# A change to a kernel

A Trainium2 kernel in Tile for eight cores. Each change is traced through the code before it is run; then its result is given, and at the end why.

## The inputs

From the reference program:

~~~python
D_MODEL = 1024
BATCH = 1
SEQ = 256
DEPTH = 2
EPS = 1e-6
MIX_DIM = D_MODEL
CONV_DIM = MIX_DIM // 2
CONV_GROUPS = 8
CONV_K = 3
LSTM_HEADS = 4
LSTM_DIM = MIX_DIM - CONV_DIM
LSTM_DH = LSTM_DIM // LSTM_HEADS
CHUNK = 128
OFF_XIN = 0
OFF_B = OFF_XIN + CONV_DIM
OFF_C = OFF_B + CONV_DIM
OFF_Q = OFF_C + CONV_DIM
OFF_K = OFF_Q + LSTM_DIM
OFF_V = OFF_K + LSTM_DIM
OFF_O = OFF_V + LSTM_DIM
OFF_IF = OFF_O + LSTM_DIM
IN_COLS = OFF_IF + 2 * LSTM_HEADS
N_MEM = 256
X_HEADS = 4
X_DH = D_MODEL // X_HEADS
P_HEADS = 8
N_KEYS = 128
N_EXPERTS = N_KEYS * N_KEYS
P_QDIM = 256
P_HALF = P_QDIM // 2
TOPK = 16
PEER_BLOCK = 128
kernel_name = 'hybrid_conv_mlstm_peer_block'
_drawn_inputs = setup_float32
def setup_float32(seed: int = 0) -> dict:
    key = jax.random.key(0)
    ks = jax.random.split(key, 24)
    def nrm(k, shape, scale):
        return jax.random.normal(k, shape, jnp.float32) * scale
    x = nrm(ks[0], (BATCH, SEQ, D_MODEL), 1.0)
    mem = nrm(ks[1], (BATCH, N_MEM, D_MODEL), 1.0)
    g_mix = 1.0 + nrm(ks[2], (DEPTH, D_MODEL), 0.02)
    w_in = nrm(ks[3], (DEPTH, D_MODEL, IN_COLS), D_MODEL ** -0.5)
    b_i = nrm(ks[4], (DEPTH, LSTM_HEADS), 0.1)
    b_f = 3.0 + nrm(ks[5], (DEPTH, LSTM_HEADS), 0.1)
    b_if = jnp.concatenate([b_i, b_f], axis=-1)
    conv_w = nrm(ks[6], (DEPTH, CONV_K, CONV_DIM), CONV_K ** -0.5)
    conv_b = nrm(ks[7], (DEPTH, CONV_DIM), 0.02)
    g_head = 1.0 + nrm(ks[8], (DEPTH, LSTM_DIM), 0.02)
    w_out = nrm(ks[9], (DEPTH, MIX_DIM, D_MODEL), MIX_DIM ** -0.5)
    g_xattn = 1.0 + nrm(ks[10], (DEPTH, D_MODEL), 0.02)
    g_mem = 1.0 + nrm(ks[11], (DEPTH, D_MODEL), 0.02)
    w_xq = nrm(ks[12], (DEPTH, D_MODEL, D_MODEL), D_MODEL ** -0.5)
    w_xk = nrm(ks[13], (DEPTH, D_MODEL, D_MODEL), D_MODEL ** -0.5)
    w_xv = nrm(ks[14], (DEPTH, D_MODEL, D_MODEL), D_MODEL ** -0.5)
    w_xo = nrm(ks[15], (DEPTH, D_MODEL, D_MODEL), D_MODEL ** -0.5)
    g_ffn = 1.0 + nrm(ks[16], (DEPTH, D_MODEL), 0.02)
    w_pq = nrm(ks[17], (DEPTH, D_MODEL, P_HEADS * P_QDIM), D_MODEL ** -0.5)
    sub_keys = nrm(ks[18], (DEPTH, P_HEADS, 2, N_KEYS, P_HALF), P_HALF ** -0.5)
    u_experts = nrm(ks[19], (DEPTH, N_EXPERTS, D_MODEL), D_MODEL ** -0.5)
    v_experts = nrm(ks[20], (DEPTH, N_EXPERTS, D_MODEL), 0.25)
    g_final = 1.0 + nrm(ks[21], (D_MODEL,), 0.02)
    return {'x': x, 'mem': mem, 'g_mix': g_mix, 'w_in': w_in, 'b_if': b_if, 'conv_w': conv_w,
            'conv_b': conv_b, 'g_head': g_head, 'w_out': w_out, 'g_xattn': g_xattn, 'g_mem': g_mem,
            'w_xq': w_xq, 'w_xk': w_xk, 'w_xv': w_xv, 'w_xo': w_xo, 'g_ffn': g_ffn, 'w_pq': w_pq,
            'sub_keys': sub_keys, 'u_experts': u_experts, 'v_experts': v_experts, 'g_final': g_final}
def setup_float32(seed=0):
    import zlib
    import numpy as np
    out = dict(_drawn_inputs(seed))
    spreads = {}
    factors = {'g_xattn': 7.31, 'g_mem': 5.779, 'g_final': 7.542, 'g_ffn': 3.146}
    for name, (base, spread) in spreads.items():
        noise = np.random.default_rng([zlib.crc32(name.encode()), seed]).standard_normal(out[name].shape)
        drawn = base * np.exp(spread * noise) if base else spread * noise
        out[name] = __import__('jax').numpy.asarray(drawn.astype(out[name].dtype))
    for name, factor in factors.items():
        out[name] = (out[name] * factor).astype(out[name].dtype)
    return out
def setup_inputs():
    return {k: jnp.asarray(v).astype(jnp.bfloat16) for k, v in setup_float32(0).items()}
~~~

## The kernel

This version passes the check below. Parts that the changes do not touch are left out, as marked.

~~~python
import concourse.bass as bass
import concourse.tile as tile
from concourse import mybir
ALL = ("core_a", "core_b", "hbm")
PAIR = ("core_a", "core_b")
BF = mybir.dt.bfloat16
F32 = mybir.dt.float32
HF = mybir.dt.float16
U32 = mybir.dt.uint32
I32 = mybir.dt.int32
OP = mybir.AluOpType
AF = mybir.ActivationFunctionType
# ... lines 13 to 15 left out
T = 256
BLOCKS = [(0, 0, 1, 16), (16, 1, 1, 8), (24, 2, 2, 5), (34, 4, 4, 3), (46, 8, 8, 1)]
def input_shard_spec():
    return {
# ... lines 20 to 32 left out
        "w_pq": (None, None, ALL),
        "sub_keys": (None, ALL, None, None, None),
        "u_experts": (None, ALL, None),
        "v_experts": (None, ALL, None),
    }
def kernel(tc, ins, outs):
    nc = tc.nc
    out = outs[0]
    V, S, P, PE, SP = nc.vector, nc.scalar, nc.gpsimd, nc.tensor, nc.sync
# ... lines 42 to 48 stand in the diff
        tc.psum_pool(name="psum", bufs=4) as pp,
        tc.psum_pool(name="ptr", bufs=1) as pt,
        tc.psum_pool(name="pfill", bufs=3) as pfl,
    ):
        def ps(nm="ps"):
            return pp.tile([128, 512], F32, name=nm, tag="ps")
        def psf(nm="psf"):
            return pfl.tile([128, 512], F32, name=nm, tag="fill")
        def ptilef(nm="trf"):
            return pfl.tile([128, 1024], BF, name=nm, tag="fill")
        fillers = []
        def fill(ns):
            while ns > 0 and fillers:
                try:
                    ns -= next(fillers[0])
                except StopIteration:
                    fillers.pop(0)
            if ns > 0:
                warm(ns)
        def finish(gen):
            while gen in fillers:
# ... lines 70 to 76 stand in the diff
            d = SP.dma_start(out=out, in_=in_)
            if len(bulk) >= 3:
                tc.add_manual_dep(d.ins, bulk[-3].ins.name, mybir.DependencyInfo(mybir.DependencyClass.Sync, mybir.DependencyReason.DATA), reason="load pacing")
            bulk.append(d)
            return d
        def ptile(nm="tr", dt=BF):
            return pt.tile([128, 1024], dt, name=nm, tag="tr")
        pid = SP.partition_id()
        head = pid // 2
        pid_pe = PE.partition_id()
# ... lines 87 to 102 stand in the diff
            t = pool.tile([128, 8, n], BF, name=nm, tag=tag or nm)
            step = 8 if n < 256 else 4
            for k in range(0, 8, step):
                load(t[:, k : k + step, :], src[k * 128 : k * 128 + step * 128, :].rearrange("(k p) n -> p k n", p=128))
# ... lines 107 to 144 stand in the diff
        V.memset(ident[:], 0.0)
        P.affine_select(out=ident[:], in_=ident[:], compare_op=OP.not_equal, fill=1.0, base=0, pattern=[[-1, 128]], channel_multiplier=1)
        ident16 = cp.tile([128, 128], HF, name="ident16")
        V.tensor_copy(ident16[:], ident[:])
        identf = cp.tile([128, 128], F32, name="identf")
        V.tensor_copy(identf[:], ident[:])
        onesf = cp.tile([128, 128], F32, name="onesf")
        V.memset(onesf[:], 1.0)
        tri = cp.tile([128, 128], F32, name="tri")
        P.affine_select(out=tri[:], in_=onesf[:], compare_op=OP.is_ge, fill=0.0, base=0, pattern=[[1, 128]], channel_multiplier=-1)
        cmask = cp.tile([128, 128], BF, name="cmask")
        V.memset(cmask[:], 0.0)
        P.affine_select(out=cmask[:], in_=cmask[:], compare_op=OP.is_ge, fill=-1e30, base=0, pattern=[[1, 128]], channel_multiplier=-1)
        ones_bf = cp.tile([128, 128], BF, name="ones_bf")
        V.memset(ones_bf[:], 1.0)
        wide = cp.tile([128, 512], BF, name="wide")
        V.memset(wide[:], 1.0)
        iota_i = cp.tile([128, 256], I32, name="iota_i")
# ... lines 163 to 168 stand in the diff
        code = cp.tile([128, 54], U32, name="code")
# ... lines 170 to 186 stand in the diff
            with tc.collective(replica_groups=GROUPS, shared_outs=[i[0] for i in items], sems=len(items), stream=turn[0] % 4) as cc:
                incs = [cc.remote_dma_broadcast_einops(dst, src, remote_sem=sem, **{kind: pat}) for sem, (dst, src, kind, pat) in zip(cc.sems, items)]
                for sem, inc, item in zip(cc.sems, incs, items):
                    cc.wait_inc(sem, inc, acquire=[item[0]])
        epsc = cp.tile([128, 1], F32, name="epsc")
        V.memset(epsc[:], EPS)
        def rsqrt(dst, src, scale):
            S.activation(dst, src, AF.Ln, bias=epsc[:], scale=scale)
            S.activation(dst, dst, AF.Exp, scale=-0.5)
        def norm_gather(xT, gcol, nm, lo=False):
            xg = sp.tile([128, T], HF, name="xg")
            V.tensor_scalar(xg[:], xT, gcol, None, OP.mult)
            xgT = ap.tile([128, 8, T], HF, name=f"xgT_{nm}", tag="xgT", bufs=2)
            items = [(xgT[:], xg[:], "repeat", "R p f -> S p R f")]
            parts = [xgT]
            if lo:
                xl = sp.tile([128, T], HF, name="xl")
                V.scalar_tensor_tensor(xl[:], xT, gcol, xg[:], OP.mult, OP.subtract)
                xlT = ap.tile([128, 8, T], HF, name=f"xlT_{nm}", tag="xgT", bufs=2)
                items.append((xlT[:], xl[:], "repeat", "R p f -> S p R f"))
                parts.append(xlT)
            item, part = sumsq(xT)
            items.append(item)
            broadcast(*items)
            return parts, part
        def sumsq(xT):
# ... lines 213 to 219 left out
            part = sp.tile([8, 2, T], BF, name="sspart")
            return (part[:].rearrange("p h t -> p (h t)"), row[:].rearrange("p h t -> p (h t)"), "repeat", "R p f -> S (R p) f"), part
        def rstd_of(part, bc=True, halves=(0, 1), ro=0):
# ... lines 223 to 235 left out
        def proj(dst, w, lo, n, parts):
            for h, xp in enumerate(parts):
                for k in range(8):
                    PE.matmul(dst, lhsT=w[:, k, lo : lo + n], rhs=xp[:, k, :], start=(h == 0 and k == 0), stop=(h == len(parts) - 1 and k == 7))
        def proj_t(dst, w, lo, n, parts, a):
            for h, xp in enumerate(parts):
# ... lines 242 to 258 stand in the diff
                    trm = ptilef("trm")
                    for k in range(8):
                        PE.transpose(trm[:, k * 128 : k * 128 + 128], mem_sb[:, a, k * 128 : k * 128 + 128], ident[:])
                    V.tensor_copy(memT[:, :, a * 128 : a * 128 + 128], trm[:].rearrange("p (k t) -> p k t", k=8))
                    yield 430
                pm = psf("pm")
                for a in range(2):
                    V.tensor_scalar(rdiag[:, a, :], identf[:], rsm[:, a : a + 1], None, OP.mult)
                    PE.matmul(pm[:, a * 128 : a * 128 + 128], lhsT=onesf[:], rhs=rdiag[:, a, :], start=True, stop=True)
                V.tensor_copy(rsmb[:], pm[:, 0:256])
                yield 430
            mg = stg.tile([128, 8, T], HF, name="mg")
            ml = stg.tile([128, 8, T], HF, name="ml")
            def scale(k):
# ... lines 273 to 285 stand in the diff
            proj(pv[:, 0:256], w["wv"], 0, 128, [mg])
            yield 860
            vT = stg.tile([128, T], HF, name="vT")
            V.tensor_tensor(vT[:], pv[:, 0:256], rsmb[:], OP.mult)
            vTa = stg.tile([128, 8, T], HF, name="vTa")
            broadcast((vTa[:], vT[:], "repeat", "R p f -> S p R f"))
            kT = stg.tile([128, 2, 2, T], HF, name="kT")
            pk = psf("pk")
            kf = stg.tile([128, 2, T], F32, name="kf", tag="wT")
            for b in range(2):
                proj(pk[:, b * T : b * T + T], w["wk"], b * 128, 128, [mg, ml])
                yield 1710
# ... lines 298 to 304 stand in the diff
                    k = 2 * k2 + kk
                    for n, (b, h) in enumerate([(0, 0), (0, 1), (1, 0), (1, 1)]):
                        PE.matmul(pq[:, kk * T : kk * T + T], lhsT=wqT[:, b, k, :], rhs=kT[:, h, b, :], start=(n == 0), stop=(n == 3))
                pq2 = pq[:].rearrange("p (k m) -> p k m", k=2)
                S.copy(qk[:, 0, 2 * k2 : 2 * k2 + 2, :], pq2)
# ... lines 310 to 316 stand in the diff
                    for mb in range(2):
                        o = (2 * h + mb) * 128
                        for q in range(2):
                            r = 2 * (2 * hh + h) + q
                            PE.matmul(pvo[:, o : o + 128], lhsT=vTa[:, r, mb * 128 : mb * 128 + 128], rhs=w["wxo"][:, r, :], start=(q == 0), stop=(q == 1))
                S.copy(vo[:, 2 * hh : 2 * hh + 2].rearrange("p h b d -> p (h b d)"), pvo[:])
                yield 430
            dst["vo"] = vo
            kyT = stg.tile([128, 2, 128], BF, name="kyT")
            trk = ptilef("trk")
# ... lines 327 to 333 stand in the diff
                for k in range(8):
                    PE.transpose(trw[:, k * 128 : k * 128 + 128], w["wpq"][:, k, p * 128 : p * 128 + 128], ident[:])
                V.tensor_copy(wT[:], trw[:])
                yield 430
                for h in range(2):
                    pw = psf("pw")
                    for k in range(4):
                        kk = 4 * h + k
                        PE.matmul(pw[:, k * 128 : k * 128 + 128], lhsT=wT[:, kk * 128 : kk * 128 + 128], rhs=kyT[:, p, :], start=True, stop=True)
# ... lines 343 to 353 stand in the diff
                yield 430
                for h in range(2):
                    dst = uT[:, 4 * h : 4 * h + 4, i * 128 : i * 128 + 128]
                    src = tru[:, 512 * h : 512 * h + 512].rearrange("p (k e) -> p k e", k=4)
                    if h == 0:
# ... lines 359 to 370 stand in the diff
                proj_t(pv[:, a * 256 : a * 256 + 130], w, 448, 130, xgT, a)
            rstd, rcol = rstd_of(part)
            gt = sp.tile([128, 2, 2], F32, name="gt")
# ... lines 374 to 388 stand in the diff
            qT = sp.tile([128, T], HF, name="qT")
            V.scalar_tensor_tensor(qT[:], pqk[:, 0:256], 128.0 ** -0.5, rstd, OP.mult, OP.mult)
            kT = sp.tile([128, T], HF, name="kTm")
            V.tensor_tensor(kT[:], pqk[:, 256:512], rstd, OP.mult)
            vv = sp.tile([128, 2, 128], HF, name="vv")
            for a in range(2):
                V.tensor_scalar(vv[:, a, :], pv[:, a * 256 : a * 256 + 128], rcol[:, a : a + 1], None, OP.mult)
            pr = ps("prow")
# ... lines 397 to 405 left out
            V.tensor_tensor(crow[:], pr[0:1, 0:256], nb[:], OP.add)
# ... lines 407 to 411 left out
            V.tensor_scalar(nmrow[:], mrow[:], -1.0, None, OP.mult)
# ... lines 413 to 431 stand in the diff
            pd = ps("pd")
# ... lines 433 to 439 stand in the diff
            PE.matmul(pd[:, 256:384], lhsT=ident[:], rhs=cmask[:], start=False, stop=True)
            dw = sp.tile([128, 384], F32, name="dw")
            S.activation(dw[:, 0:256], pd[:, 0:256], AF.Exp, bias=ccol[:, 0:1])
            S.activation(dw[:, 256:384], pd[:, 256:384], AF.Exp, bias=ccol[:, 1:2])
            pe_ = ps("pen")
            PE.matmul(pe_[:, 0:256], lhsT=onesf[0:1, :], rhs=erow[:], start=True, stop=True)
# ... lines 446 to 466 stand in the diff
            V.scalar_tensor_tensor(dd[:], zo[:], 1.0, dd[:], OP.add, OP.mult)
            S.activation(dd[:], dd[:], AF.Ln)
            S.activation(dd[:], dd[:], AF.Exp, scale=-1.0)
            hl = sp.tile([128, T], F32, name="hl", tag="en")
# ... lines 471 to 479 stand in the diff
            V.scalar_tensor_tensor(yl[:], hl[:], cols[:, 7 + l : 8 + l], hr[:], OP.mult, OP.mult)
# ... lines 481 to 483 left out
            fill(2600)
            pf = ps("pf")
            wo = mid[l]["wo"]
            woc = mid[l]["woc"]
# ... lines 488 to 491 left out
            xn = sp.tile([128, T], F32, name="xT", bufs=2)
# ... lines 493 to 503 stand in the diff
            for n, (xp, h) in enumerate(terms):
                for k in range(8):
                    PE.matmul(pss[:, 0:256], lhsT=xp[:, k, half], rhs=qk[:, h, k, :], start=(n == 0 and k == 0), stop=(n == 2 and k == 7))
            _, rc = rstd_of(part, bc=False, halves=(half,))
            r16 = sp.tile([128, 1], F32, name="r16")
            V.tensor_scalar(r16[:], rc, 1.0 / 16, None, OP.mult)
            mx = sp.tile([128, 1], F32, name="mx")
            V.reduce_max(mx[:], pss[:, 0:256], axis=AX.X)
            V.scalar_tensor_tensor(mx[:], mx[:], -1.0, r16[:], OP.mult, OP.mult)
            pr = sp.tile([128, 256], F32, name="pr", tag="dw")
            z = sp.tile([128, 1], F32, name="z")
            S.activation(pr[:], pss[:, 0:256], AF.Exp, bias=mx[:], scale=r16[:], accum_out=z[:])
# ... lines 516 to 522 stand in the diff
            pT = sp.tile([128, 2, 128], HF, name="pT", tag="yl")
# ... lines 524 to 532 stand in the diff
                    PE.matmul(pf[:, 0:256], lhsT=vo[:, h, b, :], rhs=pTa[:, 2 * h : 2 * h + 2, b, :], start=(h == 0 and b == 0), stop=(h == 3 and b == 1))
# ... lines 534 to 540 stand in the diff
            sv = gp.tile([128, 2, 16], F32, name="sv", bufs=2)
            for h in range(2):
                V.max(sv[:, h, 0:8], sc[:, 2 * a + h, :])
                yield
            for h in range(2):
                V.match_replace(sc2[:, h, :], sv[:, h, 0:8], sc[:, 2 * a + h, :], -3e38)
                yield
# ... lines 548 to 562 left out
            wv = gp.tile([128, 16], F32, name="wv", bufs=2)
# ... lines 564 to 585 left out
            for h in range(2):
                V.tensor_tensor(e[:, h], iota_bf[:, None, 0:16].broadcast_to([128, 16, 16]), rk[:, h, :, None].broadcast_to([128, 16, 16]), OP.is_equal)
                yield
            V.reciprocal(gz[:], gz[:])
            yield
            r48 = gp.tile([128, 3, 16], HF, name="r48", bufs=2)
            V.tensor_scalar(r48[:, 2, :], ge[:], gz[:], None, OP.mult)
            yield
            V.tensor_tensor(e[:], e[:], si[:, :, None, :].broadcast_to([128, 2, 16, 16]), OP.mult)
            yield
# ... lines 596 to 602 stand in the diff
            rT = gp.tile([16, 3, 128], HF, name="rT", bufs=2)
            V.tensor_copy(rT[:], trr[0:16, 0:384].rearrange("p (q t) -> p q t", q=3))
# ... lines 605 to 611 stand in the diff
            V.tensor_tensor(at[:], iota8[:], q[:, 0].broadcast_to([128, 128, 8]), OP.is_equal)
            V.tensor_tensor(bt[:], iota8[:], q[:, 1].broadcast_to([128, 128, 8]), OP.is_equal)
            V.tensor_tensor(at[:], at[:], q[:, 2].broadcast_to([128, 128, 8]), OP.mult)
            return at, bt
        def gates(gs, ab, c):
            at, bt = ab
            for t4 in range(2):
                pg = ps("pg")
                for tt in range(4):
                    t = 4 * t4 + tt
# ... lines 622 to 634 stand in the diff
                pk = ps("psc")
                for k in range(8):
                    PE.matmul(pk[:, 0:256], lhsT=xgT[:, k, a * 128 : a * 128 + 128], rhs=wr[:, k, :], start=(k == 0), stop=(k == 7))
                pks.append(pk)
            rstd, rcol = rstd_of(part)
            while fillers:
                fill(100)
            hT = gp.tile([128, 8, T], HF, name="hT", tag="gr", bufs=2)
# ... lines 643 to 647 left out
            def act_mm(i2):
# ... lines 649 to 655 left out
                if i2 < RAW:
                    an = gp.tile([128, 2, T], F32, name="an", tag="at", bufs=2)
                    S.copy(an[:].rearrange("p b t -> p (b t)"), pa[:])
                    P.tensor_tensor(an[:], an[:], rstd[:, None, :].broadcast_to([128, 2, T]), OP.mult)
                    pas[i2] = an[:].rearrange("p b t -> p (b t)")
            def gelu(i2):
                S.activation(wa[:, 2 * i2 : 2 * i2 + 2, :].rearrange("p i t -> p (i t)"), pas[i2], AF.Gelu)
# ... lines 663 to 670 stand in the diff
            live = [g0, g1]
            while live[0] is g0:
                for g in list(live):
                    if next(g, 1) == 1:
# ... lines 675 to 708 stand in the diff
            S.preload_act_table_set(LNEXP)
            warm(1500)
            ods = []
            for a in range(2):
                for i4 in range(4):
                    wi = wa[:, 4 * i4 : 4 * i4 + 4, a * 128 : a * 128 + 128].rearrange("p i (r t) -> p i r t", r=8)
                    V.tensor_tensor(wi, wi, grs[a][:, :, 4 * i4 : 4 * i4 + 4, :].rearrange("p r i t -> p i r t"), OP.mult)
# ... lines 716 to 734 left out
            xn = sp.tile([128, T], F32, name="xT", bufs=2)
            V.tensor_tensor(xn[:], pz[:, 0:256], xT, OP.add)
            return xn[:]
        def load_woc(l):
            t = wp.tile([64, 8, 128], BF, name=f"woc{l}", tag="woc")
            load(t[:], ins["w_out"][l, 0:512, :].rearrange("(k p) n -> p k n", p=64))
            return t
        def load_out(l):
            return dict(wo=load_wo(l), woc=load_woc(l))
        def until(dst, key):
            while key not in dst:
# ... lines 746 to 786 stand in the diff
        fo = sp.tile([128, 256], HF, name="fo", tag="yl")
        V.tensor_copy(fo[:], trf[:, 0:256])
        fa = ap.tile([128, 8, 256], HF, name="fa", tag="gat", bufs=2)
        item, part = sumsq(xT)
        broadcast(item, (fa[:], fo[:], "repeat", "R p f -> S p R f"))
        _, rcol = rstd_of(part, bc=False)
        yo = ap.tile([128, 2, 8, 128], BF, name="yo", tag="xgT", bufs=2)
# ... lines 794 to 796 left out
~~~

## The check

Each version is built for the chip and then run in the instruction-level simulator with its race detector on. The run must end, and the outputs must be finite and agree with the reference within bounds. A version can fail by a data race, a semaphore race, a deadlock, NaN or inf, wrong values, a read of memory that it has not written, or a refusal by the build. The simulator fills memory that was never written with NaN and refuses most reads of bytes that still belong to an earlier tile. Tile gives a tile its slot at its first write; tiles of one tag take their slots in the order in which the code first writes them, while other ready work may be reordered; a deadlock over slots is found when the kernel is built. The race detector takes semaphore waits and drains, with what follows from them, as order. Queue order serves between TensorE's matmuls and transposes, except in the row-tile case below; on another engine it does not order a compute instruction's write after an earlier compute instruction's read, whatever the distance. It also counts as data races, when nothing orders them, two engines on one PSUM bank and 32-partition quadrant, reads included; two matmuls from different row tiles of one tiling mode into one bank and quadrant; and two Pool instructions in which different Q7 cores both read or both write the same 16 partitions, the cores being counted from each operand's start partition. A wait on an engine's compute instruction covers its earlier compute instructions. Most reads of SBUF or PSUM bytes last written under another tensor's name are refused, padding included.

## Change 1, to the kernel above

~~~diff
--- before.py
+++ after.py
@@ -42,7 +42,7 @@
     with (
         tc.sbuf_pool(name="const", bufs=1) as cp,
         tc.sbuf_pool(name="wts", bufs=1) as wp,
-        tc.sbuf_pool(name="ustage", bufs=3) as usp,
+        tc.sbuf_pool(name="ustage", bufs=5) as usp,
         tc.sbuf_pool(name="experts", bufs=1) as ep,
         tc.sbuf_pool(name="act", bufs=1) as ap,
         tc.sbuf_pool(name="small", bufs=1) as sp,
@@ -70,7 +70,7 @@
                 fill(100)
         def warm(ns):
             pw = psf("warm")
-            for _ in range(max(1, int(ns) // 213)):
+            for _ in range(max(1, int(ns) // 480)):
                 PE.matmul(pw[:], lhsT=ones_bf[:], rhs=wide[:], start=True, stop=True)
         bulk = []
         def load(out, in_):
@@ -87,16 +87,19 @@
         par = pid_pe % 2
         x_sb = cp.tile([128, 2, 128], BF, name="x_sb")
         S.dma_start(out=x_sb[:], in_=ins["x"][0].rearrange("(a p) d -> p a d", p=128))
+        gvec = cp.tile([32, 128], BF, name="gvec")
+        V.memset(gvec[:], 0.0)
+        S.dma_start(out=gvec[0:2, :], in_=ins["g_mix"][:, :])
+        S.dma_start(out=gvec[2:4, :], in_=ins["g_xattn"][:, :])
+        S.dma_start(out=gvec[4:6, :], in_=ins["g_ffn"][:, :])
+        S.dma_start(out=gvec[6:7, :], in_=ins["g_final"][:].rearrange("(a d) -> a d", a=1))
         vecs = cp.tile([64, 128], BF, name="vecs")
         V.memset(vecs[:], 0.0)
-        S.dma_start(out=vecs[0:2, :], in_=ins["g_mix"][:, :])
-        S.dma_start(out=vecs[2:4, :], in_=ins["g_xattn"][:, :])
-        S.dma_start(out=vecs[4:6, :], in_=ins["g_ffn"][:, :])
-        S.dma_start(out=vecs[6:7, :], in_=ins["g_final"][:].rearrange("(a d) -> a d", a=1))
-        S.dma_start(out=vecs[7:9, :], in_=ins["g_head"][:, :])
-        S.dma_start(out=vecs[9:15, 0:64], in_=ins["conv_w"][:, :, :].rearrange("l k c -> (l k) c"))
-        S.dma_start(out=vecs[15:17, 0:64], in_=ins["conv_b"][:, :])
-        S.dma_start(out=vecs[17:33, :], in_=ins["g_mem"][:, :].rearrange("l (k d) -> (l k) d", d=128))
+        def load_vecs():
+            P.dma_start(out=vecs[7:9, :], in_=ins["g_head"][:, :])
+            P.dma_start(out=vecs[9:15, 0:64], in_=ins["conv_w"][:, :, :].rearrange("l k c -> (l k) c"))
+            P.dma_start(out=vecs[15:17, 0:64], in_=ins["conv_b"][:, :])
+            P.dma_start(out=vecs[17:33, :], in_=ins["g_mem"][:, :].rearrange("l (k d) -> (l k) d", d=128))
         bif_row = cp.tile([1, 2, 2], BF, name="bif_row")
         SP.dma_start(out=bif_row[0:1], in_=ins["b_if"][:, :].rearrange("l (q h) -> l q h", h=4)[:, :, bass.ds(head, 1)].rearrange("l q o -> o l q"))
         def load_kxn(pool, nm, src, n, eng, tag=None):
@@ -107,38 +110,34 @@
             return t
         def load_win(l):
             t = wp.tile([128, 8, 706], BF, name=f"win{l}", tag="win")
+            win[l] = t
             w = ins["w_in"][l]
-            segs = [
-                (448, 128, head * 128 + 2560),
-                (576, 1, head + 3584),
-                (577, 1, head + 3588),
-                (192, 128, head * 128 + 1536),
-                (320, 128, head * 128 + 2048),
-                (578, 128, head * 128 + 3072),
-                (0, 64, pid * 64),
-                (64, 64, pid * 64 + 1024),
-                (128, 64, pid * 64 + 512),
+            groups = [
+                [(448, 128, head * 128 + 2560), (576, 1, head + 3584), (577, 1, head + 3588)],
+                [(192, 128, head * 128 + 1536), (320, 128, head * 128 + 2048)],
+                [(578, 128, head * 128 + 3072)],
+                [(0, 64, pid * 64), (64, 64, pid * 64 + 1024), (128, 64, pid * 64 + 512)],
             ]
-            for o, n, c in segs:
-                load(t[:, :, o : o + n], w[:, bass.ds(c, n)].rearrange("(k p) n -> p k n", p=128))
-            return t
+            for g in groups:
+                for o, n, c in g:
+                    load(t[:, :, o : o + n], w[:, bass.ds(c, n)].rearrange("(k p) n -> p k n", p=128))
+                yield
         def load_wo(l):
             t = wp.tile([128, 4, 128], BF, name=f"wout{l}", tag="wout")
             load(t[:], ins["w_out"][l, 512:1024, :].rearrange("(k p) n -> p k n", p=128))
             return t
-        win = [load_win(0), None]
-        stage_cm = tc.sbuf_pool(name="stage", bufs=1)
-        stg = stage_cm.__enter__()
-        mem_sb = stg.tile([128, 2, 1024], BF, name="mem_sb", tag="wqT")
-        def load_mid(l):
-            wv = load_kxn(stg, f"wv{l}", ins["w_xv"][l], 128, SP, tag="wv")
-            wk = load_kxn(stg, f"wk{l}", ins["w_xk"][l], 256, SP, tag="wk")
-            wq = load_kxn(stg, f"wq{l}", ins["w_xq"][l], 256, SP, tag="wq")
-            wxo = load_kxn(stg, f"wxo{l}", ins["w_xo"][l], 128, SP, tag="wxo")
-            wpq = load_kxn(stg, f"wpq{l}", ins["w_pq"][l], 256, SP, tag="wpq")
-            keys = stg.tile([128, 2, 128], BF, name=f"keys{l}", tag="keys")
-            load(keys[:], ins["sub_keys"][l, 0].rearrange("p k c -> k p c"))
-            return dict(wk=wk, wv=wv, wq=wq, wxo=wxo, wpq=wpq, keys=keys)
+        win = [None, None]
+        def load_mid(l, stg):
+            w = {}
+            w["wv"] = load_kxn(stg, f"wv{l}", ins["w_xv"][l], 128, SP)
+            w["wk"] = load_kxn(stg, f"wk{l}", ins["w_xk"][l], 256, SP)
+            yield w
+            w["wq"] = load_kxn(stg, f"wq{l}", ins["w_xq"][l], 256, SP)
+            w["wxo"] = load_kxn(stg, f"wxo{l}", ins["w_xo"][l], 128, SP)
+            w["wpq"] = load_kxn(stg, f"wpq{l}", ins["w_pq"][l], 256, SP)
+            w["keys"] = stg.tile([128, 2, 128], BF, name=f"keys{l}")
+            load(w["keys"][:], ins["sub_keys"][l, 0].rearrange("p k c -> k p c"))
+            yield w
         LNEXP = "natural_log_exp_and_others"
         S.preload_act_table_set(LNEXP)
         ident = cp.tile([128, 128], BF, name="ident")
@@ -163,6 +162,30 @@
         P.iota(iota_i[:], pattern=[[1, 256]], base=0, channel_multiplier=0)
         iota_bf = cp.tile([128, 128], HF, name="iota_bf")
         V.tensor_copy(iota_bf[:], iota_i[:, 0:128])
+        load_vecs()
+        cols = cp.tile([128, 64], F32, name="cols")
+        gcols = cp.tile([128, 8], F32, name="gcols")
+        trv = ptile("trv")
+        PE.transpose(trv[:, 0:32], gvec[:], ident[0:32, 0:32])
+        V.tensor_copy(gcols[:], trv[:, 0:8])
+        trx = ptile("trx")
+        for a in range(2):
+            PE.transpose(trx[:, a * 128 : a * 128 + 128], x_sb[:, a, :], ident[:])
+        x0 = sp.tile([128, T], F32, name="xT", bufs=2)
+        V.tensor_copy(x0[:], trx[:, 0:256])
+        xT = x0[:]
+        bif = cp.tile([128, 2, 2], F32, name="bif")
+        taps = cp.tile([64, 6, 64], BF, name="taps")
+        def make_cols():
+            trv = ptile("trv")
+            PE.transpose(trv[:, 0:64], vecs[:], ident[0:64, 0:64])
+            V.tensor_copy(cols[:], trv[:, 0:64])
+            ps0 = ps("psbif")
+            PE.matmul(ps0[:, 0:4], lhsT=ones_bf[0:1, :], rhs=bif_row[:].rearrange("p l q -> p (l q)"), start=True, stop=True)
+            V.tensor_copy(bif[:].rearrange("p l q -> p (l q)"), ps0[:, 0:4])
+        def make_taps():
+            for i in range(6):
+                V.tensor_scalar(taps[:, i, :], ident[0:64, 0:64], cols[0:64, 9 + i : 10 + i], None, OP.mult)
         iota8 = cp.tile([128, 128, 8], HF, name="iota8")
         V.tensor_copy(iota8[:], iota_i[:, 0:128, None].broadcast_to([128, 128, 8]))
         rank16 = iota8[:, 0:16, :]
@@ -170,17 +193,6 @@
         code_i = iota_i[:].rearrange("p (i j) -> p i j", i=16)
         for o, i0, ni, nj in BLOCKS:
             V.tensor_copy(code[:, o : o + ni * nj].rearrange("p (i j) -> p i j", i=ni), code_i[:, i0 : i0 + ni, 0:nj].bitcast(U32))
-        trv = ptile("trv")
-        PE.transpose(trv[:, 0:64], vecs[:], ident[0:64, 0:64])
-        cols = cp.tile([128, 64], F32, name="cols")
-        V.tensor_copy(cols[:], trv[:, 0:64])
-        ps0 = ps("psbif")
-        PE.matmul(ps0[:, 0:4], lhsT=ones_bf[0:1, :], rhs=bif_row[:].rearrange("p l q -> p (l q)"), start=True, stop=True)
-        bif = cp.tile([128, 2, 2], F32, name="bif")
-        V.tensor_copy(bif[:].rearrange("p l q -> p (l q)"), ps0[:, 0:4])
-        taps = cp.tile([64, 6, 64], BF, name="taps")
-        for i in range(6):
-            V.tensor_scalar(taps[:, i, :], ident[0:64, 0:64], cols[0:64, 9 + i : 10 + i], None, OP.mult)
         turn = [0]
         def broadcast(*items):
             turn[0] += 1
@@ -242,17 +254,18 @@
                 for k in range(8):
                     PE.matmul(dst, lhsT=xp[:, k, a * 128 : a * 128 + 128], rhs=w[:, k, lo : lo + n], start=(h == 0 and k == 0), stop=(h == len(parts) - 1 and k == 7))
         rsm = cp.tile([128, 2], F32, name="rsm")
-        memT = stg.tile([128, 8, T], BF, name="memT")
+        memT = cp.tile([128, 8, T], BF, name="memT")
         rsmb = cp.tile([128, T], F32, name="rsmb")
-        def load_mem():
+        def load_mem(mem_sb):
             for a in range(2):
                 load(mem_sb[:, a, :], ins["mem"][0, a * 128 : a * 128 + 128, :])
-        def prep_gen(l, w, dst):
+        def prep_gen(l, w, dst, stg, mem_sb=None):
             if l == 0:
                 ssm = cp.tile([128, 2], F32, name="ssm")
                 junk = stg.tile([128, 1024], BF, name="junk", tag="wT")
                 for a in range(2):
                     S.activation(junk[:], mem_sb[:, a, :], AF.Square, accum_out=ssm[:, a : a + 1])
+                    yield 600
                 rsqrt(rsm[:], ssm[:], 1.0 / 1024)
                 rdiag = stg.tile([128, 2, 128], F32, name="rdiag")
                 for a in range(2):
@@ -273,13 +286,14 @@
                 gm = cols[:, 17 + 8 * l + k : 18 + 8 * l + k]
                 S.activation(mg[:, k, :], memT[:, k, :], AF.Copy, scale=gm)
                 V.scalar_tensor_tensor(ml[:, k, :], memT[:, k, :], gm, mg[:, k, :], OP.mult, OP.subtract)
-            wqT = stg.tile([128, 2, 8, 128], BF, name="wqT")
+            for k in range(8):
+                scale(k)
+                yield 400
+            wqT = stg.tile([128, 2, 8, 128], BF, name="wqT", tag="wqT")
             for b in range(2):
                 trq = ptilef("trq")
                 for k in range(8):
                     PE.transpose(trq[:, k * 128 : k * 128 + 128], w["wq"][:, k, b * 128 : b * 128 + 128], ident[:])
-                for k in range(4):
-                    scale(4 * b + k)
                 yield 430
                 V.tensor_copy(wqT[:, b], trq[:].rearrange("p (k d) -> p k d", k=8))
             pv = psf("pv")
@@ -298,7 +312,7 @@
                 V.tensor_tensor(kf[:, b], pk[:, b * T : b * T + T], rsmb[:], OP.mult)
                 S.copy(kT[:, 0, b], kf[:, b])
                 V.tensor_tensor(kT[:, 1, b], kf[:, b], kT[:, 0, b], OP.subtract)
-            qk = wp.tile([128, 2, 8, T], HF, name=f"qk{l}")
+            qk = wp.tile([128, 2, 8, T], HF, name=f"qk{l}", tag="qk")
             for k2 in range(4):
                 pq = psf("pqk")
                 for kk in range(2):
@@ -310,7 +324,7 @@
                 yield 860
                 V.tensor_tensor(qk[:, 1, 2 * k2 : 2 * k2 + 2, :], pq2, qk[:, 0, 2 * k2 : 2 * k2 + 2, :], OP.subtract)
             dst["qk"] = qk
-            vo = wp.tile([128, 4, 2, 128], HF, name=f"vo{l}")
+            vo = wp.tile([128, 4, 2, 128], HF, name=f"vo{l}", tag="vo")
             for hh in range(2):
                 pvo = psf("pvw")
                 for h in range(2):
@@ -327,7 +341,7 @@
             for p in range(2):
                 PE.transpose(trk[:, p * 128 : p * 128 + 128], w["keys"][:, p, :], ident[:])
             V.tensor_copy(kyT[:].rearrange("p b t -> p (b t)"), trk[:, 0:256])
-            wr = wp.tile([128, 8, 256], HF, name=f"wr{l}")
+            wr = wp.tile([128, 8, 256], HF, name=f"wr{l}", tag="wr")
             for p in range(2):
                 wT = stg.tile([128, 1024], BF, name="wT", tag="wT")
                 trw = ptilef("trw")
@@ -343,11 +357,11 @@
                     S.copy(wr[:, 4 * h : 4 * h + 4, p * 128 : p * 128 + 128], pw[:].rearrange("p (k n) -> p k n", k=4))
                 yield 430
             dst["wr"] = wr
-        def u_gen(l, uT):
-            prev = None
+        def u_gen(l, uT, vt):
             for i in range(16):
                 un = usp.tile([128, 1024], BF, name="un")
                 load(un[:], ins["u_experts"][l, i * 128 : i * 128 + 128, :])
+                load(vt[:, i, :], ins["v_experts"][l, i * 128 : i * 128 + 128, :])
                 tru = ptilef("tru")
                 for k in range(8):
                     PE.transpose(tru[:, k * 128 : k * 128 + 128], un[:, k * 128 : k * 128 + 128], ident[:])
@@ -359,12 +373,11 @@
                         V.tensor_copy(dst, src)
                     else:
                         S.copy(dst, src)
-        def load_v(l, vt, lo, hi):
-            for i in range(lo, hi):
-                load(vt[:, i, :], ins["v_experts"][l, i * 128 : i * 128 + 128, :])
         def mixer(l, xT):
             w = win[l]
             xgT, part = norm_gather(xT, cols[:, l : l + 1], f"mix{l}", lo=(l == 0))
+            if l == 0:
+                make_cols()
             fill(2600)
             pv = ps("pvg")
             for a in range(2):
@@ -374,15 +387,12 @@
             for a in range(2):
                 V.scalar_tensor_tensor(gt[:, :, a], pv[:, a * 256 + 128 : a * 256 + 130], rcol[:, a : a + 1], bif[:, l, :], OP.mult, OP.add)
             nf = sp.tile([128, 2], F32, name="nf")
-            V.tensor_scalar(nf[:], gt[:, 1, :], -1.0, None, OP.mult)
-            af = sp.tile([128, 2], F32, name="af")
-            V.tensor_tensor(af[:], nf[:], gt[:, 1, :], OP.max)
-            ef = sp.tile([128, 2], F32, name="ef")
-            S.activation(ef[:], af[:], AF.Exp, scale=-1.0)
+            V.tensor_scalar(nf[:], gt[:, 1, :], -1.0, 80.0, OP.mult, OP.min)
             lf = sp.tile([128, 2], F32, name="lf")
-            S.activation(lf[:], ef[:], AF.Ln, bias=1.0)
+            S.activation(lf[:], nf[:], AF.Exp)
+            S.activation(lf[:], lf[:], AF.Ln, bias=1.0)
             nlf = sp.tile([128, 2], F32, name="nlf")
-            V.scalar_tensor_tensor(nlf[:], nf[:], 0.0, lf[:], OP.max, OP.add)
+            V.scalar_tensor_tensor(nlf[:], gt[:, 1, :], -1.0, lf[:], OP.mult, OP.max)
             pqk = ps("pqk")
             proj(pqk[:, 0:256], w, 192, 128, xgT)
             proj(pqk[:, 256:512], w, 320, 128, xgT)
@@ -413,19 +423,8 @@
             V.tensor_scalar(erow[:], erow[:], 42.0, None, OP.min)
             po = ps("po")
             proj(po[:, 0:256], w, 578, 128, xgT)
-            zo = sp.tile([128, T], F32, name="zo")
-            V.tensor_tensor(zo[:], po[:, 0:256], rstd, OP.mult)
-            V.tensor_scalar(zo[:], zo[:], -42.0, None, OP.max)
-            S.activation(zo[:], zo[:], AF.Exp, scale=-1.0)
             pcv = ps("pcv")
             proj(pcv[:, 0:256], w, 0, 128, xgT)
-            u1 = sp.tile([64, T], F32, name="u1")
-            V.tensor_tensor(u1[:], pcv[0:64, 0:256], rstd[0:64], OP.mult)
-            u2 = sp.tile([64, T], F32, name="u2")
-            V.tensor_tensor(u2[:], pcv[64:128, 0:256], rstd[64:128], OP.mult)
-            u = sp.tile([64, T + 2], HF, name="u")
-            V.memset(u[:, 0:2], 0.0)
-            V.tensor_tensor(u[:, 2 : T + 2], u1[:], u2[:], OP.mult)
             pss = ps("pss")
             PE.matmul(pss[:, 0:256], lhsT=kT[:, 0:128], rhs=qT[:], start=True, stop=True)
             PE.matmul(pss[:, 256:384], lhsT=kT[:, 128:256], rhs=qT[:, 128:256], start=True, stop=True)
@@ -433,7 +432,7 @@
             for a in range(2):
                 PE.matmul(pd[:, 384 + a : 385 + a], lhsT=crow[:, a * 128 : a * 128 + 128], rhs=onesf[0:1, 0:1], start=True, stop=True)
             ccol = sp.tile([128, 2], F32, name="ccol")
-            V.tensor_copy(ccol[:], pd[:, 384:386])
+            S.copy(ccol[:], pd[:, 384:386])
             PE.matmul(pd[:, 0:256], lhsT=onesf[0:1, :], rhs=nmrow[:], start=True, stop=False)
             PE.matmul(pd[:, 0:128], lhsT=ident[:], rhs=cmask[:], start=False, stop=True)
             PE.matmul(pd[:, 256:384], lhsT=onesf[0:1, :], rhs=nmrow[:, 128:256], start=True, stop=False)
@@ -446,21 +445,33 @@
             en = sp.tile([128, T], F32, name="en")
             S.activation(en[:], pe_[:, 0:256], AF.Exp)
             proj(pcv[0:64, 256:512], w, 128, 64, xgT)
+            zo = sp.tile([128, T], F32, name="zo")
+            V.tensor_tensor(zo[:], po[:, 0:256], rstd, OP.mult)
+            V.tensor_scalar(zo[:], zo[:], -42.0, None, OP.max)
+            S.activation(zo[:], zo[:], AF.Exp, scale=-1.0)
+            u1 = sp.tile([64, T], F32, name="u1")
+            V.tensor_tensor(u1[:], pcv[0:64, 0:256], rstd[0:64], OP.mult)
+            u2 = sp.tile([64, T], F32, name="u2")
+            V.tensor_tensor(u2[:], pcv[64:128, 0:256], rstd[64:128], OP.mult)
+            u = sp.tile([64, T + 2], HF, name="u")
+            V.memset(u[:, 0:2], 0.0)
+            V.tensor_tensor(u[:, 2 : T + 2], u1[:], u2[:], OP.mult)
+            sd = sp.tile([128, 384], HF, name="sd")
+            V.tensor_tensor(sd[:], pss[:, 0:384], dw[:], OP.mult)
             bg = sp.tile([64, T], F32, name="bg", tag="u2")
             V.tensor_tensor(bg[:], pcv[0:64, 256:512], rstd[0:64], OP.mult)
-            sd = sp.tile([128, 384], HF, name="sd")
-            V.tensor_tensor(sd[:], pss[:, 0:384], dw[:], OP.mult)
             pn = ps("pn")
             PE.matmul(pn[:, 256:512], lhsT=ones_bf[:], rhs=sd[:, 0:256], start=True, stop=False)
             PE.matmul(pn[:, 384:512], lhsT=ones_bf[:], rhs=sd[:, 256:384], start=False, stop=True)
             PE.matmul(pn[:, 0:256], lhsT=vv[:, 0, :], rhs=sd[:, 0:256], start=True, stop=False)
             PE.matmul(pn[:, 128:256], lhsT=vv[:, 1, :], rhs=sd[:, 256:384], start=False, stop=True)
+            if l == 0:
+                make_taps()
             pcc = ps("pcc")
             for k in range(3):
                 PE.matmul(pcc[0:64, 0:256], lhsT=taps[:, 3 * l + k, :], rhs=u[:, k : k + T], start=(k == 0), stop=(k == 2))
             yc = sp.tile([64, T], HF, name="yc")
             V.scalar_tensor_tensor(yc[:], pcc[0:64, 0:256], cols[0:64, 15 + l : 16 + l], bg[:], OP.add, OP.mult)
-            fill(2500)
             dd = sp.tile([128, T], F32, name="dd")
             S.activation(dd[:], pn[:, 256:512], AF.Abs)
             V.tensor_tensor(dd[:], dd[:], en[:], OP.max)
@@ -471,9 +482,9 @@
             V.tensor_tensor(hl[:], pn[:, 0:256], dd[:], OP.mult)
             hsq = sp.tile([128, T], HF, name="hsq")
             S.activation(hsq[:], hl[:], AF.Square)
+            fill(2600)
             ph = ps("ph")
             PE.matmul(ph[:, 0:256], lhsT=ones_bf[:], rhs=hsq[:], start=True, stop=True)
-            fill(1500)
             hr = sp.tile([128, T], F32, name="hr", tag="zo")
             rsqrt(hr[:], ph[:, 0:256], 1.0 / 128)
             yl = sp.tile([128, T], HF, name="yl")
@@ -493,11 +504,10 @@
             V.tensor_tensor(xn[:], pf[:, 0:256], xT, OP.add)
             return xn[:]
         def xattn(l, xT):
-            (xgT, xlT), part = norm_gather(xT, cols[:, 2 + l : 3 + l], f"xa{l}", lo=True)
-            if l == 0:
-                until(prep[0], "qk")
+            (xgT, xlT), part = norm_gather(xT, gcols[:, 2 + l : 3 + l], f"xa{l}", lo=True)
             fill(2600)
-            qk, vo = prep[l]["qk"], prep[l]["vo"]
+            until(prep[l], "qk")
+            qk = prep[l]["qk"]
             half = bass.ds(par * 128, 128)
             pss = ps("xs")
             terms = [(xgT, 0), (xgT, 1), (xlT, 0)]
@@ -516,7 +526,7 @@
             V.reciprocal(z[:], z[:])
             pb = sp.tile([128, 256], HF, name="pb")
             V.tensor_scalar(pb[:], pr[:], z[:], None, OP.mult)
-            fill(1700)
+            fill(900)
             trp = ptile("trp", HF)
             for b in range(2):
                 PE.transpose(trp[:, b * 128 : b * 128 + 128], pb[:, b * 128 : b * 128 + 128], ident16[:])
@@ -524,9 +534,9 @@
             V.tensor_copy(pT[:], trp[:, 0:256].rearrange("p (b t) -> p b t", b=2))
             pTa = ap.tile([128, 8, 2, 128], HF, name=f"pTa{l}", tag="gat", bufs=2)
             broadcast((pTa[:].rearrange("p r b t -> p r (b t)"), pT[:].rearrange("p b t -> p (b t)"), "repeat", "R p f -> S p R f"))
-            if l == 0:
-                until(prep[0], "vo")
-            fill(2200)
+            fill(1300)
+            until(prep[l], "vo")
+            vo = prep[l]["vo"]
             pf = ps("xf")
             for h in range(4):
                 for b in range(2):
@@ -534,7 +544,7 @@
             xn = sp.tile([128, T], F32, name="xT", bufs=2)
             V.tensor_tensor(xn[:], pf[:, 0:256], xT, OP.add)
             return xn[:]
-        def route(l, a, pk, rcol, sc, sc2, dst):
+        def route(gp, l, a, pk, rcol, sc, sc2, dst):
             sca = sc[:, 2 * a : 2 * a + 2, :]
             V.scalar_tensor_tensor(sca.bitcast(U32), pk[:, 0:256].rearrange("p (a k) -> p a k", a=2).bitcast(U32), 0xFFFFFF80, iota_i[:, None, 0:128].bitcast(U32).broadcast_to([128, 2, 128]), OP.bitwise_and, OP.bitwise_or)
             yield
@@ -596,7 +606,7 @@
             with nc.allow_low_precision("one nonzero integer below 128 per sum"):
                 V.tensor_reduce(r48[:, 0:2, :], e[:], axis=AX.X, op=OP.add)
             dst.append(r48)
-        def send_routes(r48):
+        def send_routes(gp, r48):
             trr = ptile("trr", HF)
             for q in range(3):
                 PE.transpose(trr[0:16, q * 128 : q * 128 + 128], r48[:, q, :], ident16[:])
@@ -605,7 +615,7 @@
             prs = gp.tile([128, 3, 16], HF, name="prs", bufs=2)
             broadcast((prs[:], rT[:], "rearrange", "R m q (S t) -> S (R m) q t"))
             return prs
-        def one_hots(prs, c):
+        def one_hots(gp, prs, c):
             at = gp.tile([128, 128, 8], HF, name="at", tag="at", bufs=2)
             bt = gp.tile([128, 128, 8], HF, name="bt", tag="bt", bufs=2)
             q = prs[:, :, None, 8 * c : 8 * c + 8]
@@ -622,13 +632,11 @@
                     PE.matmul(pg[:, tt * 128 : tt * 128 + 128], lhsT=bt[:, :, t], rhs=at[:, :, t], start=True, stop=True)
                 o = 8 * c + 4 * t4
                 S.copy(gs[:, :, :, o : o + 4].rearrange("p s i t -> p t (s i)"), pg[:].rearrange("p (t i) -> p t i", t=4))
-        def peer(l, xT):
-            (xgT,), part = norm_gather(xT, cols[:, 4 + l : 5 + l], f"pe{l}")
+        def peer(l, xT, gp):
+            (xgT,), part = norm_gather(xT, gcols[:, 4 + l : 5 + l], f"pe{l}")
             uT, vt = experts[l]
             fill(2200)
-            if l == 0:
-                until(prep[0], "wr")
-                until(prep[1], "wr")
+            until(prep[l], "wr")
             wr = prep[l]["wr"]
             pks = []
             for a in range(2):
@@ -663,8 +671,8 @@
             sc = gp.tile([128, 4, 128], F32, name="sc")
             sc2 = gp.tile([128, 2, 2, 128], F32, name="sc2")
             d0, d1 = [], []
-            g0 = route(l, 0, pks[0], rcol, sc, sc2[:, 0], d0)
-            g1 = route(l, 1, pks[1], rcol, sc, sc2[:, 1], d1)
+            g0 = route(gp, l, 0, pks[0], rcol, sc, sc2[:, 0], d0)
+            g1 = route(gp, l, 1, pks[1], rcol, sc, sc2[:, 1], d1)
             for _ in range(7):
                 next(g0)
             act_mm(0)
@@ -675,34 +683,34 @@
                         live.remove(g)
             act_mm(1)
             act_mm(2)
-            prs0 = send_routes(d0[0])
+            prs0 = send_routes(gp, d0[0])
             for _ in g1:
                 pass
             act_mm(3)
             gelu(0)
             gelu(1)
             gelu(2)
-            prs1 = send_routes(d1[0])
+            prs1 = send_routes(gp, d1[0])
             act_mm(4)
             gelu(3)
             gss = [gp.tile([128, 8, 16, 16], HF, name="gs", bufs=2) for _ in range(2)]
             grs = [gp.tile([128, 8, 16, 16], HF, name="gr", tag="gr", bufs=2) for _ in range(2)]
             def send_gates(a):
                 broadcast((grs[a][:].rearrange("p r i t -> p r (i t)"), gss[a][:].rearrange("p s i t -> p s (i t)"), "rearrange", "R p S f -> S p R f"))
-            ab = one_hots(prs0, 0)
+            ab = one_hots(gp, prs0, 0)
             act_mm(5)
             gates(gss[0], ab, 0)
             gelu(4)
-            ab = one_hots(prs0, 1)
+            ab = one_hots(gp, prs0, 1)
             act_mm(6)
             gelu(5)
             gates(gss[0], ab, 1)
             send_gates(0)
-            ab = one_hots(prs1, 0)
+            ab = one_hots(gp, prs1, 0)
             act_mm(7)
             gelu(6)
             gates(gss[1], ab, 0)
-            ab = one_hots(prs1, 1)
+            ab = one_hots(gp, prs1, 1)
             gelu(7)
             gates(gss[1], ab, 1)
             send_gates(1)
@@ -746,41 +754,42 @@
                 fill(100)
         def new_experts(l):
             return ep.tile([128, 8, 2048], BF, name=f"uT{l}", tag="uT"), ep.tile([128, 16, 1024], BF, name=f"vt{l}", tag="vt")
-        trx = ptile("trx")
-        for a in range(2):
-            PE.transpose(trx[:, a * 128 : a * 128 + 128], x_sb[:, a, :], ident[:])
-        x0 = sp.tile([128, T], F32, name="xT", bufs=2)
-        V.tensor_copy(x0[:], trx[:, 0:256])
-        xT = x0[:]
         ENG = {mybir.EngineType.PE, mybir.EngineType.Activation, mybir.EngineType.DVE}
-        mid, prep, experts = [load_out(0), None], [{}, {}], [None, None]
-        load_mem()
-        midw = load_mid(0)
-        experts[0] = new_experts(0)
-        with tc.manual_schedule(engines=ENG):
-            fillers.append(prep_gen(0, midw, prep[0]))
-            xT = mixer(0, xT)
-            load_v(0, experts[0][1], 0, 8)
-            fillers.append(prep_gen(1, load_mid(1), prep[1]))
-            fillers.append(u_gen(0, experts[0][0]))
-            xT = xattn(0, xT)
-            load_v(0, experts[0][1], 8, 16)
-            while len(fillers) > 1:
-                fill(100)
-        stage_cm.__exit__(None, None, None)
-        with tc.sbuf_pool(name="peer", bufs=1, reuse_waits="tile") as gp:
-            with tc.manual_schedule(engines=ENG):
-                xT = peer(0, xT)
-                win[1] = load_win(1)
-                mid[1] = load_out(1)
-                experts[1] = new_experts(1)
-                fillers.append(u_gen(1, experts[1][0]))
-                xT = mixer(1, xT)
-                load_v(1, experts[1][1], 0, 16)
-                xT = xattn(1, xT)
-                xT = peer(1, xT)
+        mid, prep, experts = [None, None], [{}, {}], [None, None]
+        wgen = load_win(0)
+        next(wgen)
+        for l in range(2):
+            with tc.sbuf_pool(name=f"stage{l}", bufs=1, reuse_waits="tile") as stg:
+                mem_sb = None
+                if l == 0:
+                    mem_sb = stg.tile([128, 2, 1024], BF, name="mem_sb", tag="wqT")
+                    load_mem(mem_sb)
+                    next(wgen)
+                mgen = load_mid(l, stg)
+                midw = next(mgen)
+                if l == 0:
+                    for _ in wgen:
+                        pass
+                    mid[0] = load_out(0)
+                next(mgen)
+                experts[l] = new_experts(l)
+                fillers.append(prep_gen(l, midw, prep[l], stg, mem_sb))
+                fillers.append(u_gen(l, *experts[l]))
+                with tc.manual_schedule(engines=ENG):
+                    if l == 0:
+                        warm(4000)
+                    xT = mixer(l, xT)
+                    xT = xattn(l, xT)
+                    until(prep[l], "wr")
+            with tc.sbuf_pool(name=f"peer{l}", bufs=1, reuse_waits="tile") as gp:
+                with tc.manual_schedule(engines=ENG):
+                    xT = peer(l, xT, gp)
+                    if l == 0:
+                        for _ in load_win(1):
+                            pass
+                        mid[1] = load_out(1)
         xf = sp.tile([128, T], HF, name="xf", tag="ao")
-        V.tensor_scalar(xf[:], xT, cols[:, 6:7], None, OP.mult)
+        V.tensor_scalar(xf[:], xT, gcols[:, 6:7], None, OP.mult)
         trf = ptile("trf", HF)
         for a in range(2):
             PE.transpose(trf[:, a * 128 : a * 128 + 128], xf[:, a * 128 : a * 128 + 128], ident16[:])
~~~

### Trace

1. The diff, in its order.
- `ustage` bufs go 3 to 5 (tile `un`, 2 KiB per partition).
- `warm` issues fewer matmuls: the divisor goes 213 to 480.
- New tile `gvec` [32,128] BF takes g_mix, g_xattn, g_ffn and g_final. `vecs` keeps rows 7 to 32, loaded by `load_vecs` on the Pool queue.
- `load_win` and `load_mid` become generators; the stage pool is passed in.
- New tiles `cols` (moved) and `gcols` [128,8]. `make_cols` and `make_taps` become functions. x0 is built earlier.
- `memT` moves to `cp`; `prep_gen` takes `stg` and `mem_sb`; `scale` gets its own loop; tags `qk`, `vo` and `wr` are shared by both layers.
- `u_gen` also loads `vt`; `load_v` goes away.
- In `mixer`, `make_cols()` goes after `norm_gather`, the forget-gate softplus is rewritten, `ccol` is copied by ScalarE, and `zo`, `u1`, `u2`, `u` and `sd` are reordered.
- `xattn`, `peer` and the final scaling take `gcols`; `gp` becomes an argument.
- The driver becomes a loop over l with pools `stage{l}` and `peer{l}`.

2. `ustage` grows by 2 x 2048 = 4096 bytes per partition, while the stage pool stops being shared across layers and `memT` (4096 bytes) moves into `cp`. Many tile sizes are in left-out lines, so no total can be formed. `warm(4000)` gives 8 matmuls into one `fill` tile, each `start=True, stop=True`, reading `ones_bf` and `wide`, both memset earlier. Nothing reads the product. Closed.

3. `gvec`: `V.memset(gvec[:], 0.0)` covers 32 rows, then DMAs write 0:2, 2:4, 4:6 and 6:7. The transpose reads [32,128] with `ident[0:32, 0:32]` and writes `trv[:, 0:32]`; `gcols` copies columns 0 to 7. Resulting layout: columns 0 and 1 are g_mix, 2 and 3 g_xattn, 4 and 5 g_ffn, 6 g_final. `ident` is finished before this point, and the BF PSUM read by VectorE is allowed by the Trainium skill's PSUM page. Closed.

4. `vecs`: memset over 64 rows, then rows 7:9, 9:15, 15:17 and 17:33. Rows 0 to 6 are now only zero. Every consumer of `cols[:, 0..6]` must therefore have moved to `gcols`. Consumers printed:
- `xattn`: `gcols[:, 2 + l : 3 + l]`, moved.
- `peer`: `gcols[:, 4 + l : 5 + l]`, moved.
- the final scaling: `gcols[:, 6:7]`, moved.
- `mixer`: `xgT, part = norm_gather(xT, cols[:, l : l + 1], f"mix{l}", lo=(l == 0))`, a context line, not moved.

5. Is `cols` written before that read at l = 0? Its tile is declared by `cols = cp.tile([128, 64], F32, name="cols")`, with no write beside it. The only printed write is `V.tensor_copy(cols[:], trv[:, 0:64])` inside `make_cols`. The old top-level write was deleted in the `trv` hunk. `make_cols` is called only at `if l == 0: make_cols()`, after `norm_gather` has emitted its instructions.
Could something earlier run it? The driver for l = 0 calls `next(wgen)`, the loads, `fillers.append(prep_gen(...))`, `fillers.append(u_gen(...))`, `warm(4000)` and then `mixer(0, xT)`. `warm` does not advance the fillers, and none of these calls `make_cols`.
So the first touch of `cols` is `V.tensor_scalar(xg[:], xT, gcol, None, OP.mult)` with gcol = `cols[:, 0:1]`. Nothing has written those bytes, and the tile has not even had the first write that gives it a slot. The following `V.scalar_tensor_tensor(xl[:], xT, gcol, xg[:], ...)` reads the same column. Scheduling cannot help: the write is traced after the reads, so it has to wait for them.

6. What would the column hold if the order were otherwise? `cols[:, 0]` and `cols[:, 1]` come from zeroed rows of `vecs`, so the normalised input would be zero in both layers. At l = 1 `cols` is written and column 1 is 0.0, so the projections of `mixer(1)` would be zero. That is a second fault, of values, met later than step 5.

7. Among the remaining uses of `cols`: The prep filler reads `cols[:, 17 + 8 * l + k ...]`; the fillers first advance in `fill(2600)`, after `make_cols()`. `make_taps` reads `cols[0:64, 9..14]` and stands before the `pcc` matmuls. `bif` is written in `make_cols`, before `gt`. These close.

8. The softplus: nf = min(-f, 80), lf = ln(1 + e^nf), nlf = max(-f, lf). For f = 3, e^-3 is 0.0498, lf is 0.0486 and max(-3, 0.0486) = 0.0486, correct. For -f above 80 the maximum takes -f. e^80 is about 5.5e34, finite in fp32. Closed for f near 3.

9. The reordering in `mixer`. `zo` reads `po`, and `u1` and `u2` read `pcv[:, 0:256]`, now after `proj(pcv[0:64, 256:512], ...)`. That group has `start=True` in the same bank, but the first group had finished, and by the Trainium skill's PSUM page `first_mm` clears bits, not data. So columns 0 to 255 survive. `ccol` by `S.copy` reads `pd` before the later matmuls in trace order, and Tile orders that pair. `ps` has 4 slots. In first-write order pcv, pss, pd and pe_ are live together; `po`, taken just before pcv, is still read by `zo` after `pe_` has been written. Is a fifth tile needed?
po, pcv, pss, pd, pe_ share four slots, so `pe_` needs a slot while `po` is unread until `zo`, traced after `en`.

10. That last count needs care. `pe_` is first written at `PE.matmul(pe_[:, 0:256], ...)`. Its slot must come from the tile four earlier, which is `po`. `zo` is the last reader of `po` and stands after `pe_` in the code. If the release of `po` waits only for `zo`, then `zo` needs `po` and `rstd` alone, not `pe_`; on VectorE nothing traced between waits for `pe_`. The `S.copy` of `ccol` and the `dw` activations precede on ScalarE and do not need it. PE holds at the `pe_` matmul until `zo` has read, and `zo` can proceed. It costs a stall, no cycle, provided the manual order lets VectorE run on. Closed on the printed lines.

11. The driver. `win[l] = t` is set in the first `next(wgen)`, and the remaining groups are exhausted before `mixer(0)`. `midw` is one dict, completed by the second `next(mgen)`. Tags `win`, `qk`, `vo`, `wr`, `uT` and `vt` are rewritten for l = 1 after their l = 0 readers are traced. `until(prep[l], "wr")` ends the stage tiles' use before the pool closes, while `u_gen` draws on `usp`, `uT` and `vt` and on no stage tile. Closed.

12. Weighing. The certain and earliest fault is step 5: layer 0's `norm_gather` reads `cols[:, 0:1]` before its only write. The zero gain of step 6 would give wrong values but is met afterwards. The forecast is a failure as a read of never-written memory; NaN spreading from those bytes would be the same event seen later.

Verdict before the run: it reads memory that it has not written, or goes out of bounds (chance of passing: 2 in 100).

### Result

The version read memory that it had not written, or went out of bounds.

~~~text
concourse.bass_interp.WorkerFailure: Worker process crashed during simulation: 1 (exit code 1), 2 (exit code 1), 3 (exit code 1), 4 (exit code 1), 5 (exit code 1), 6 (exit code 1), 7 (exit code 1), 8 (exit code 1)
Worker 1 raised RuntimeError: Attempt to read data for sbuf tensor cols_168 (id: 20) accessed memory that's uninitialized
(The other workers' errors are in this exception's `raised`, and on stderr.)
~~~

## Trying a fix

Steps 4 and 5 found it. The message's `cols_168` is the tile `cols`, read uninitialized on all 8 workers by `norm_gather` in `mixer(0)`, before `make_cols()`. The repair must supply g_mix, and `gcols` columns 0 and 1 already hold it, so step 6's zero gains go too.

~~~diff
--- before.py
+++ after.py
@@ -376,5 +376,5 @@
         def mixer(l, xT):
             w = win[l]
-            xgT, part = norm_gather(xT, cols[:, l : l + 1], f"mix{l}", lo=(l == 0))
+            xgT, part = norm_gather(xT, gcols[:, l : l + 1], f"mix{l}", lo=(l == 0))
             if l == 0:
                 make_cols()
~~~

`gcols` is written before the driver starts, and both layers now take g_mix from rows 0 and 1 of `gvec`. Other printed reads of `cols` use columns 7 to 32, which `vecs` fills, and follow `make_cols()`. The patch adds no tile and no bytes, and the failing version already built. What remains is a race or wrong value that the early stop hid, in the per-layer pools or left-out lines. A pass is likely. Chance of passing: 80 in 100.

The patched version passed the check.

The run confirms that `gcols` is filled in time and that the reordered rest passes the check; it was not run on a chip. The patch cures the fault and gives up nothing. No other printed place needs mending. One reading goes too far: "on all 8 workers". All 8 crashed with exit code 1, but the printed read error is Worker 1's alone.

## Why change 1 failed

The deciding rule is the check's own: a VectorE read of SBUF bytes that nothing has written is refused, and here the write is traced after the read. Before change 1 the one write of `cols` stood at top level, ahead of the driver and so of `mixer`.

A chip would be harmed too (not run): layer 0 would multiply by whatever SBUF held, and in layer 1 `cols[:, 1:2]` would be 0.0 from the memset.

The trace in hindsight. The forecast before the first run was right, by the real cause. Step 5 decided it, after step 4 had found the one consumer of columns 0 to 6 that was left on `cols`. Step 6's zero gain is a real second fault by the code, which no run showed; the patched version lacks it, since the same line moves both layers to `gcols`.

Step 10's count holds: the printed order is po, pcv, pss, pd, pe_, so `po` is four tiles earlier. Its "must" goes further than the printed code: the last readers of `pd`, the `dw` activations, stand before `pe_`, so the slot of `pd` may be the one that comes free first. Neither slot gives a cycle, so the step's conclusion stands. The failing version had already been built, which settled the doubt about slots; the pass adds the values and the races of the reordered `mixer` and the pools. Steps 2 and 11 rested partly on left-out lines: no space total could be formed, and the build settled it.

To carry over. When a change splits one packed constant tile into two and delays the write of one, list every reader of the old tile and check, for each, both which tile now holds its columns and whether the write is traced before the read.
